# A change to a kernel

A Trainium2 kernel in raw Bass. Each change is traced through the code before it is run; then its result is given, and at the end why.

## The inputs

From the reference program:

~~~python
D_MODEL = 1024
BATCH = 1
SEQ = 1024
DEPTH = 1
CHUNK = 64
EPS = 1e-6
SSM_HEADS = 16
SSM_HEAD_DIM = 64
SSM_D_INNER = SSM_HEADS * SSM_HEAD_DIM
SSM_GROUPS = 2
SSM_STATE = 128
SSM_CONV = 4
SSM_XBC = SSM_D_INNER + 2 * SSM_GROUPS * SSM_STATE
GDN_HEADS = 8
GDN_DK = 128
GDN_DV = 128
GDN_KEY = GDN_HEADS * GDN_DK
GDN_VAL = GDN_HEADS * GDN_DV
GDN_CONV = 4
GDN_QKV = 2 * GDN_KEY + GDN_VAL
D_FF = 4 * D_MODEL
FFN_CONV = 3
PLE_DIM = 256
IN_SIZES = (SSM_D_INNER, SSM_XBC, SSM_HEADS, GDN_QKV, GDN_VAL, GDN_HEADS, GDN_HEADS, 2 * D_MODEL)
IN_SPLITS = tuple(sum(IN_SIZES[:j + 1]) for j in range(len(IN_SIZES) - 1))
D_IN = sum(IN_SIZES)
kernel_name = 'hybrid_ssd_deltanet_parallel_gated_block'
~~~

The reference program's inputs, by name, type and shape:

~~~text
x: float32 [1, 1024, 1024]
p: float32 [1, 1, 1024, 256]
g_mix_pre: float32 [1, 1024]
w_in: float32 [1, 1024, 8736]
conv_ssm_w: float32 [1, 4, 1536]
conv_ssm_b: float32 [1, 1536]
ssm_dt_bias: float32 [1, 16]
ssm_a_log: float32 [1, 16]
ssm_d: float32 [1, 16]
ssm_norm_g: float32 [1, 1024]
conv_gdn_w: float32 [1, 4, 3072]
gdn_dt_bias: float32 [1, 8]
gdn_a_log: float32 [1, 8]
gdn_norm_g: float32 [1, 128]
w_br_ssm: float32 [1, 1024, 1024]
w_br_gdn: float32 [1, 1024, 1024]
w_out: float32 [1, 1024, 1024]
g_mix_post: float32 [1, 1024]
g_ffn_pre: float32 [1, 1024]
w_ffn_gate: float32 [1, 1024, 4096]
w_ffn_up: float32 [1, 1024, 4096]
conv_ffn_w: float32 [1, 3, 4096]
conv_ffn_b: float32 [1, 4096]
w_ffn_down: float32 [1, 4096, 1024]
g_ffn_post: float32 [1, 1024]
w_ple_gate: float32 [1, 1024, 1024]
w_ple_proj: float32 [1, 256, 1024]
g_ple_post: float32 [1, 1024]
~~~

## The kernel

This version passes the check below. Parts that the changes do not touch are left out, as marked.

~~~python
import numpy as np
import concourse.bass as bass
from concourse import mybir
from concourse.alu_op_type import AluOpType as ALU
from contextlib import ExitStack
D_MODEL, SEQ = 1024, 1024
P = 128
KD = D_MODEL // P
NCH = SEQ // P
SSM_HEADS, SSM_HEAD_DIM, SSM_GROUPS = 16, 64, 2
HPG = SSM_HEADS // SSM_GROUPS
GDN_HEADS, GDN_DK = 8, 128
PLE_DIM = 256
D_FF = 4096
EPS = 1e-6
XBC_T, QKV_T, Z_T, GATE_T, MG_T = 12, 24, 8, 8, 16
# ... lines 17 to 24 left out
N_SPILL = 68
FFN_GROUPS = D_FF // (2 * P)
NBUF = 4
BIG = 1.0e30
TM_DT, TM_CUM, TM_EXP, TM_BETA, TM_WD, TM_LAST, N_TM = range(7)
N_LEVEL = 7
def hybrid_block_kernel(nc, x, p, g_mix_pre, w_in, conv_ssm_w, conv_ssm_b, ssm_dt_bias, ssm_a_log, ssm_d, ssm_norm_g,
# ... lines 32 to 40 left out
    x_cm = scratch("x_cm", [KD, P, SEQ])
    p_cm = scratch("p_cm", [2, P, SEQ])
    x1_cm = scratch("x1_cm", [KD, P, SEQ])
# ... lines 44 to 47 left out
    def sb(name, shape, dt=f32, c=None):
        return (c or ctx).enter_context(nc.sbuf_tensor(name, shape, dt))
    def sem(name):
        return ctx.enter_context(nc.semaphore(name))
    w_raw = sb("w_raw", [P, 2, 2048])
    w_hi = sb("w_hi", [P, 2, 1024], f32r)
    w_lo = sb("w_lo", [P, 2, 1024], f32r)
    ident = sb("ident", [P, P])
    ones = sb("ones", [P, P])
    eps_t = sb("eps_t", [P, 1])
# ... lines 58 to 68 left out
    def pcol(name, i=0):
        return par_f[:, PR[name] + i:PR[name] + i + 1]
    def pcol_at(name, i, it, per):
        return par_f[:, ds(it * per + (PR[name] + i), 1)]
    ps = ctx.enter_context(nc.psum_tensor("ps", [P, 8, 512], f32))
    def buf(b):
        return ps[:, 2 * b:2 * b + 2, :].rearrange("p a n -> p (a n)")
# ... lines 76 to 86 left out
    sub = ExitStack()
# ... lines 88 to 93 left out
    sub = ExitStack()
# ... lines 95 to 130 left out
    ph2.close()
    ph12.close()
    ph3 = ExitStack()
    act_hi3 = sb("act_hi3", [P, KD, SEQ], f32r, ph3)
    act_lo3 = sb("act_lo3", [P, KD, SEQ], f32r, ph3)
    tile3 = sb("tile3", [P, KD, SEQ], f32, ph3)
    ring3 = sb("ring3", [P, 2, SEQ], f32, ph3)
# ... lines 138 to 146 stand in the diff
    f_lo = sb("f_lo", [P, 2, 2, SEQ], f32r, sub)
    fa = sb("fa", [P, 2, SEQ], f32, sub)
    xin3 = sb("xin3", [P, SEQ + 4], f32, sub)
    sub.close()
# ... lines 151 to 159 stand in the diff
    p_rows = p.rearrange("l o (t q) d -> q (l o t) d", q=P)
    out_rows = out.rearrange("o (t q) d -> (o t) q d", q=P)
    w_in_k = w_in.rearrange("l (k q) n -> q (l k) n", q=P)
    spill_c = spill.rearrange("j q t -> q j t")
    def weights_k(w):
        return w.rearrange("l (k q) n -> q (l k) n", q=P)
# ... lines 166 to 175 left out
    unit_begun = sem("unit_begun")
    pool_met, dve_met = sem("pool_met"), sem("dve_met")
    split_done = sem("split_done")
    tile_done = [sem(f"tile_done{i}") for i in range(NBUF)]
    tile_free = [sem(f"tile_free{i}") for i in range(NBUF)]
    norm_sq = sem("norm_sq")
    norm_sum = sem("norm_sum")
    pads_done = sem("pads_done")
    norm_rs = sem("norm_rs")
    norm_h = sem("norm_h")
    hi_done = sem("hi_done")
    lo_done = sem("lo_done")
# ... lines 188 to 201 left out
        sem(n) for n in ("state_zero", "iota_done", "xd_ready", "xcd_ready", "inv_init", "s_ssm_dec", "s_gdn_dec"))
    xt_done, bt_done, vt_done, kt_done, nt_done, yt_done, ot_done = (
        sem(n) for n in ("xt_done", "bt_done", "vt_done", "kt_done", "nt_done", "yt_done", "ot_done"))
    sc_done, qk_sum, gram_mm, diag_done, off_done, st_done, yssq_done = (
        sem(n) for n in ("sc_done", "qk_sum", "gram_mm", "diag_done", "off_done", "st_done", "yssq_done"))
    prod_done, upd_mm, ks_done, qs_done, vn_done, o_done, ds_done = (
        sem(n) for n in ("prod_done", "upd_mm", "ks_done", "qs_done", "vn_done", "o_done", "ds_done"))
    qk_sq, qk_rs, dec_exp, b_copied, prod_copied, vn_copied, ysq_done, yrs_done, osq_done, orst_done = (
        sem(n) for n in ("qk_sq", "qk_rs", "dec_exp", "b_copied", "prod_copied", "vn_copied", "ysq_done", "yrs_done",
                         "osq_done", "orst_done"))
    cs_ready, x_scaled, v_scaled, qk_normed, k_scaled, m_ready, gram_done = (
        sem(n) for n in ("cs_ready", "x_scaled", "v_scaled", "qk_normed", "k_scaled", "m_ready", "gram_done"))
    mask_step, y_sum, s_ssm_new, y_mid, y_out, inv_step = (
        sem(n) for n in ("mask_step", "y_sum", "s_ssm_new", "y_mid", "y_out", "inv_step"))
    r_step, qs_scaled, s_gdn_new, o_sum, o_ssq, o_normed, yg_out = (
        sem(n) for n in ("r_step", "qs_scaled", "s_gdn_new", "o_sum", "o_ssq", "o_normed", "yg_out"))
    y_c = y_cm.rearrange("j q t -> q j t")
    N_CONST, N_PARAM_DMA = 15, 14
    def branch_weights(which, n):
        return weights_k((w_br_ssm, w_br_gdn)[which])[:, :, n * 256:(n + 1) * 256]
    y_in, mg_in, res_in, res4_in, out_kept = (
        [sem(f"{n}{i}") for i in range(2)] for n in ("y_in", "mg_in", "res_in", "res4_in", "out_kept"))
# ... lines 224 to 229 stand in the diff
    U_SMALL, U_PROJ = 0, 1
    O_PAR, O_X, O_P, O_NORM0, O_SMALL = 0, 1, 9, 11, 12
    O_XBC = 13
# ... lines 233 to 237 left out
    O_MG = O_GATE + GATE_T
    O_BRS = O_MG + MG_T
    U_BRS = 1 + N_SPILL
# ... lines 241 to 251 left out
    def uses(o0, n, it=None, per=0):
        c = (o0 + n) // NBUF
        return (o0 + n) % NBUF, c if it is None else it * (per // NBUF) + c
    def wait_tile(eng, o0, n=0, it=None, per=0):
        b, c = uses(o0, n, it, per)
        eng.wait_ge(tile_done[b], c + 1)
        return b
    def wait_buffer(eng, o0, n=0, it=None, per=0):
        b, c = uses(o0, n, it, per)
        if it is not None or c > 0:
            eng.wait_ge(tile_free[b], c)
        return b
    def raw_count(q0, n, it=None, per=0):
# ... lines 265 to 269 left out
    def load_block(eng, src, q0, n, it=None, per=0):
        slot, _ = raw_count(q0, n, it, per)
        if it is None:
            if q0 + n >= 2:
                eng.wait_ge(split_done, 4 * (q0 + n) - 6)
        else:
            eng.wait_ge(split_done, it * (4 * per) + (4 * (q0 + n) - 6))
        eng.dma_start(w_raw[:, slot, :].rearrange("p (k n) -> p k n", k=src.shape[1]), src).then_inc(raw_in[slot], 16)
    def split_unit(pool, u0, n, it=None, per=0, k=KD):
        u = u0 + n
        q = (u + 1) // 2
        slot, half = u % 2, (u + 1) % 2
        if u == 0:
            pool.wait_ge(small_in, 64)
            half = 0
# ... lines 285 to 300 left out
    def pe_unit(pe, u0, o0, n, it=None, per=0, mov=None, ready=None, per_o=None):
        mov_hi, mov_lo = mov
        u = u0 + n
        slot = u % 2
# ... lines 305 to 320 left out
    def pe_norm(pe, o, ring, nth):
        b = wait_buffer(pe, o)
        for k in range(KD):
            pe.wait_ge(norm_sq, KD * nth + k + 1)
            for half in range(2):
                last = nc.tensor.matmul(ps[:, 2 * b + half, :], ones[:, :], ring[:, k % 2, half * 512:half * 512 + 512],
                                        start=(k == 0), stop=(k == KD - 1))
            last.then_inc(norm_sum if k < KD - 1 else tile_done[b], 1)
    def act_norm_factor(act, o, rs, nth):
        b = wait_tile(act, o)
        nc.scalar.activation(rs[:, :], buf(b), ACT.Ln, scale=1.0 / D_MODEL, bias=eps_t[:, 0:1]).then_inc(tile_free[b], 1)
        act.wait_ge(tile_free[b], uses(o, 0)[1] + 1)
        nc.scalar.activation(rs[:, :], rs[:, :], ACT.Exp, scale=-0.5).then_inc(norm_rs, 1)
    def act_norm(act, o, src, ring, rs, nth, ready=None):
# ... lines 335 to 341 left out
    def dve_scale_split(dve, gname, src, ring, rs, hi, lo, nth, base):
        def low(k):
            dve.wait_ge(hi_done, base + k + 1)
            nc.vector.tensor_tensor(lo[:, k, :], ring[:, k % 2, :], hi[:, k, :].bitcast(f32), ALU.subtract).then_inc(lo_done, 1)
        dve.wait_ge(norm_rs, nth + 1)
        for k in range(KD):
            if k >= 2:
                dve.wait_ge(lo_done, base + k - 1)
            nc.vector.scalar_tensor_tensor(out=ring[:, k % 2, :], in0=src[:, k, :], scalar=pcol(gname, k), in1=rs[:, :],
                                           op0=ALU.mult, op1=ALU.mult).then_inc(norm_h, 1)
            if k >= 1:
                low(k - 1)
        low(KD - 1)
    HEAD_SP, HEAD_L, TM_SRC, TM_END = 14, 15, 2, 3
    def head_softplus(dve):
        v, step = nc.vector, [0]
# ... lines 358 to 722 left out
        v, step = nc.vector, [0]
# ... lines 724 to 737 left out
    def dve_mixer(dve):
# ... lines 739 to 757 left out
        with dve.Fori(0, NCH) as c:
# ... lines 759 to 824 left out
            for lv in range(1, N_LEVEL):
                for batch in range(2):
                    base = 4 * (lv - 1) + 2 * batch if lv < N_LEVEL - 1 else 4 * (lv - 1) + batch - 1
# ... lines 828 to 863 left out
            for batch in range(2):
# ... lines 865 to 867 left out
                v.tensor_tensor(s_gdn[:, h, :], hd(bank(batch), HA), s_gdn[:, h, :], ALU.add).then_inc(s_gdn_new, 1)
                after(dve, o_done, c * 2 + (batch + 1))
                v.tensor_tensor(qs[:, h, :], hd(bank(6 + batch), HA), qs[:, h, :], ALU.add).then_inc(o_sum, 1)
# ... lines 871 to 906 stand in the diff
    L_Y, L_MIX, L_FFN, L_X2 = KD, 3 * KD, 4 * KD, 5 * KD
    def sp_tail(sp):
        blocks = [2]
        def next_block():
            if blocks[0] < len(branch_blocks):
                load_block(sp, branch_blocks[blocks[0]], Q_BRS, blocks[0])
                blocks[0] += 1
        after(sp, ys_kept, 16 * NCH)
        after(sp, yg_kept, 16 * (NCH + 1))
        for which in range(2):
            for k in range(KD):
                i = which * KD + k
                if k >= 2 or which:
                    sp.wait_ge(lo_done, L_Y + i - 1)
                sp.dma_start(ring3[:, k % 2, :], y_cm[i][:, P * which:P * which + SEQ]).then_inc(y_in[k % 2], 16)
            for j in range(8):
                i = which * 8 + j
                if j % 2 == 0:
                    next_block()
# ... lines 926 to 987 stand in the diff
        wh, wl = (w[:, slot, :].rearrange("p (k n) -> p k n", k=2) for w in (w_hi, w_lo))
        for n in range(4):
            b = wait_buffer(pe, o, n, it, po)
            for k in range(2):
                for half in range(2):
                    dst = ps[:, 2 * b + half, :]
                    c = slice(half * 512, half * 512 + 512)
                    first = nc.tensor.matmul(dst, wh[:, k, n * P:(n + 1) * P], mov_hi[:, k, c], start=(k == 0), stop=False)
                    if n == 0 and k == 0 and half == 0:
                        first.then_inc(unit_begun, 1)
                    nc.tensor.matmul(dst, wh[:, k, n * P:(n + 1) * P], mov_lo[:, k, c], start=False, stop=False)
                    last = nc.tensor.matmul(dst, wl[:, k, n * P:(n + 1) * P], mov_hi[:, k, c], start=False, stop=(k == 1))
# ... lines 1000 to 1041 stand in the diff
            if which:
                b = wait_tile(act, O_BRG - 1)
            for k in range(KD):
                act.wait_ge(y_in[k % 2], 16 * (4 * which + k // 2 + 1))
                a(act_hi3[:, k, :], ring3[:, k % 2, :], ACT.Copy, scale=1.0 if which else pcol("ssm_norm_g", k)).then_inc(hi_done, 1)
        b = wait_tile(act, O_WO - 1)
# ... lines 1048 to 1069 stand in the diff
                t = 2 * g + i
                act.wait_ge(fconv, at_it(it, 12, 3 * t + 3))
                a(fa[:, i, :], fa[:, i, :], ACT.Gelu_apprx_tanh).then_inc(gelu_done, 1)
            for i in range(2):
                b, c = uses(o, 2 + i, it, PO)
                act.wait_ge(tile_free[b], c + 1)
# ... lines 1076 to 1132 stand in the diff
                hi = act_hi3[:, k, :].bitcast(f32)
                if which:
                    v.tensor_tensor(act_lo3[:, k, :], ring3[:, k % 2, :], hi, ALU.subtract).then_inc(lo_done, 1)
                else:
                    v.scalar_tensor_tensor(out=act_lo3[:, k, :], in0=ring3[:, k % 2, :], scalar=pcol("ssm_norm_g", k), in1=hi,
                                           op0=ALU.mult, op1=ALU.subtract).then_inc(lo_done, 1)
            for j in range(8):
                b = wait_tile(dve, (O_BRS, O_BRG)[which], j)
# ... lines 1141 to 1146 left out
                else:
                    if j >= 2:
                        dve.wait_ge(mixed, KD + j - 1)
                    v.tensor_tensor(sq3[:, j % 2, :], buf(b), mg3[:, j % 2, :], ALU.mult).then_inc(tile_free[b], 1)
                    dve.wait_ge(tile_free[b], uses(O_BRG, j)[1] + 1)
                    nc.vector.sem_inc(gated, 1)
                    v.tensor_tensor(tile3[:, j, :], tile3[:, j, :], sq3[:, j % 2, :], ALU.add).then_inc(mixed, 1)
# ... lines 1154 to 1165 stand in the diff
        def gu(it, g, u, q, o):
            for i in range(2):
                t = 2 * g + i
                def col_of(name, n):
                    return pcol(name, n) if it is None else pcol_at(name, n, it, 4)
                b = wait_tile(dve, o, i, it, PO)
                if it is not None or t > 0:
# ... lines 1173 to 1181 left out
            for i in range(2):
# ... lines 1183 to 1185 left out
                if it is not None or g > 0:
                    dve.wait_ge(f_lo_done, at_it(it, 4, t - 1))
                v.tensor_tensor(ring3[:, i, :], buf(b), fa[:, i, :], ALU.mult).then_inc(tile_free[b], 1)
            for i in range(2):
                t = 2 * g + i
                dve.wait_ge(f_hi_done, at_it(it, 4, t + 1))
                v.tensor_tensor(f_lo[:, g % 2, i, :], ring3[:, i, :], f_hi[:, g % 2, i, :].bitcast(f32), ALU.subtract).then_inc(f_lo_done, 1)
        def dn(it, g, u, q, o):
# ... lines 1194 to 1243 stand in the diff
            if t >= 2:
                b, c = uses(O_X, t - 2)
                sp.wait_ge(tile_done[b], c + 1)
            sp.dma_start(xrow[:, t % 2, :], x_rows[t]).then_inc(x_in[t % 2], 16)
# ... lines 1248 to 1254 left out
        for kind, col, tiles, j0, o0 in PROJ:
            def load(it, n):
                if n % 2 == 0:
                    c0 = col + P * n
                    src = w_in_k[:, :, c0:c0 + 2 * P] if it is None else w_in_k[:, :, ds(it * (4 * P) + c0, 2 * P)]
# ... lines 1260 to 1264 left out
    def _(pool):
# ... lines 1266 to 1275 left out
        for m, op, base, fill in ((ident, ALU.not_equal, 0, 1.0), (tri, ALU.is_ge, 0, 0.0), (m_incl, ALU.is_ge, 0, -BIG),
                                  (m_strict, ALU.is_gt, 0, -BIG)):
# ... lines 1278 to 1281 left out
        for kind, col, tiles, j0, o0 in PROJ:
# ... lines 1283 to 1286 left out
    def _(pe):
# ... lines 1288 to 1306 left out
        mov = (act_hi, act_lo)
        pe_unit(pe, U_SMALL, O_SMALL, 0, mov=mov, ready=(lo_done, 0))
        for kind, col, tiles, j0, o0 in PROJ:
# ... lines 1310 to 1351 left out
        for half in range(2):
            v = ssm_d.rearrange("o (k two) -> two (o k)", two=2)[half:half + 1, :]
            act.dma_start(d_ch[64 * half:64 * half + 64, :], v.broadcast_to([64, KD]), allow_slow_non_contiguous=True).then_inc(params_in, 16)
        for row, n, bias, a_log in ((ROW_DT, SSM_HEADS, ssm_dt_bias, ssm_a_log), (ROW_A, GDN_HEADS, gdn_dt_bias, gdn_a_log),
                                    (ROW_U, GDN_HEADS, gdn_dt_bias, gdn_a_log)):
# ... lines 1357 to 1389 left out
        for kind, col, tiles, j0, o0 in PROJ:
# ... lines 1391 to 1439 left out
        for kind, col, tiles, j0, o0 in PROJ:
# ... lines 1441 to 1490 left out
~~~

## The check

Each version is built for the chip and then run in the instruction-level simulator with its race detector on. The run must end, and the outputs must be finite and agree with the reference within bounds. A version can fail by a data race, a semaphore race, a deadlock, NaN or inf, wrong values, a read of memory that it has not written, or a refusal by the build. The simulator fills memory that was never written with NaN and refuses most reads of bytes that still belong to an earlier tile.

## Change 1, to the kernel above

~~~diff
--- before.py
+++ after.py
@@ -138,9 +138,9 @@
     sub = ExitStack()
     mg3 = sb("mg3", [P, 2, SEQ], f32, sub)
     sq3 = sb("sq3", [P, 2, SEQ], f32, sub)
-    res3 = sb("res3", [P, 2, SEQ], f32, sub)
+    res3 = sb("res3", [P, KD, SEQ], f32, sub)
     rs3 = sb("rs3", [P, SEQ], f32, sub)
-    acc3 = sb("acc3", [P, SEQ], f32, sub)
+    acc3 = sb("acc3", [P, 2, SEQ], f32, sub)
     sub.close()
     sub = ExitStack()
     f_hi = sb("f_hi", [P, 2, 2, SEQ], f32r, sub)
@@ -151,9 +151,15 @@
     sub = ExitStack()
     pj = sb("pj", [P, KD, SEQ], f32, sub)
     fa_again = sb("fa_again", [P, 2, SEQ], f32, sub)
-    p_hi4 = sb("p_hi4", [P, 2, SEQ], f32r, sub)
-    p_lo4 = sb("p_lo4", [P, 2, SEQ], f32r, sub)
+    rs4 = sb("rs4", [P, SEQ + 4], f32, sub)
     res4 = sb("res4", [P, 2, SEQ], f32, sub)
+    sub_p = ExitStack()
+    p_hi4 = sb("p_hi4", [P, 2, SEQ], f32r, sub_p)
+    p_lo4 = sb("p_lo4", [P, 2, SEQ], f32r, sub_p)
+    sub_p.close()
+    sub_p = ExitStack()
+    out_st = sb("out_st", [P, 2, SEQ], f32, sub_p)
+    sub_p.close()
     sub.close()
     ph3.close()
     x_rows = x.rearrange("o (t q) d -> (o t) q d", q=P)
@@ -224,6 +230,7 @@
     p4_in, x1_kept = sem("p4_in"), sem("x1_kept")
     gated, mixed, acc_done, x1_step, x2_step, e_done, fin_step = (
         sem(n) for n in ("gated", "mixed", "acc_done", "x1_step", "x2_step", "e_done", "fin_step"))
+    late_sum, late_ln = sem("late_sum"), sem("late_ln")
     sq_done, gelu_done, f_hi_done, p_hi_done, fconv, f_lo_done, p_lo_done = (
         sem(n) for n in ("sq_done", "gelu_done", "f_hi_done", "p_hi_done", "fconv", "f_lo_done", "p_lo_done"))
     block = ctx.enter_context(nc.Block())
@@ -871,36 +878,64 @@
         out_sums(NCH)
         out_scale(NCH)
         out_gate(NCH)
-    U_BRG, U_WO, U_FFN = U_BRS + 8, U_BRS + 16, U_BRS + 24
+    HALF = SEQ // 2
+    U_BRG, U_WO, U_F0 = U_BRS + 8, U_BRS + 16, U_BRS + 32
+    U_F1 = U_F0 + 8
     Q_BRS = 1 + N_SPILL // 2
-    Q_FFN = Q_BRS + 12
+    Q_F0 = Q_BRS + 16
+    Q_F1 = Q_F0 + 4
     O_BRG, O_WO = O_BRS + 8, O_BRS + 16
-    O_N1 = O_WO + 8
-    O_N2 = O_N1 + 1
-    O_FFN = O_N2 + 1
+    O_WO_PAIR = [[O_WO + i for i in (0, 1, 2, 3)], [O_WO + i for i in (4, 6, 7, 9)]]
+    O_N1, O_N2 = O_WO + 5, O_WO + 8
+    O_F0 = O_WO + 10
+    O_F1 = O_F0 + 4
     FFN_ITERS = (FFN_GROUPS - 2) // 2
     GU_U, DN_U, GU_Q, DN_Q, GU_O, DN_O = 4, 2, 2, 1, 4, 8
-    U_LOOP, Q_LOOP, O_LOOP = U_FFN + 2 * GU_U + DN_U, Q_FFN + 2 * GU_Q + DN_Q, O_FFN + 2 * GU_O + DN_O
+    U_LOOP, Q_LOOP, O_LOOP = U_F1 + GU_U + DN_U, Q_F1 + GU_Q + DN_Q, O_F1 + GU_O + DN_O
     PU, PQ, PO = 2 * (GU_U + DN_U), 2 * (GU_Q + DN_Q), 2 * (GU_O + DN_O)
     U_LAST, Q_LAST, O_LAST = U_LOOP + FFN_ITERS * PU, Q_LOOP + FFN_ITERS * PQ, O_LOOP + FFN_ITERS * PO
-    O_N3 = O_LAST + DN_O
-    U_PP, Q_PP, O_PP = U_LAST + DN_U, Q_LAST + DN_Q, O_N3 + 1
-    U_PG, Q_PG, O_PG = U_PP + 2, Q_PP + 1, O_PP + 8
-    O_N4 = O_PG + 8
-    O_OUT = O_N4 + 1
+    O_LAST_PAIR = [[O_LAST + i for i in (0, 1, 2, 3)], [O_LAST + i for i in (4, 5, 7, 8)]]
+    U_PP, Q_PP, O_PP = U_LAST + DN_U, Q_LAST + DN_Q, O_LAST + 9
+    O_PP_TILE = [O_PP + i for i in (0, 1, 3, 4, 5, 6, 7, 8)]
+    O_N3 = [O_LAST + 6, O_PP + 2]
+    U_PG, Q_PG, O_PG = U_PP + 2, Q_PP + 1, O_PP + 9
+    O_PG_PAIR = [[O_PG + i for i in (0, 1, 2, 3)], [O_PG + i for i in (4, 6, 7, 12)]]
+    O_N4 = [O_PG + 5, O_PG + 13]
+    O_OUT = [O_PG + i for i in (8, 9, 10, 11, 14, 15, 16, 17)]
     def at_it(it, per, const):
         return const if it is None else it * per + const
-    def ffn_steps(eng, gate_up, down):
-        gate_up(None, 0, U_FFN, Q_FFN, O_FFN)
-        gate_up(None, 1, U_FFN + GU_U, Q_FFN + GU_Q, O_FFN + GU_O)
-        down(None, 0, U_FFN + 2 * GU_U, Q_FFN + 2 * GU_Q, O_FFN + 2 * GU_O)
+    def in_half(h):
+        return slice(h * HALF, h * HALF + HALF)
+    def pair_of(t, h, m):
+        return t[:, 2 * m:2 * m + 2, in_half(h)]
+    def by_two(ap):
+        return ap.rearrange("p (a n) -> p a n", a=2)
+    SQUARES = [("n1", 0, 0), ("n1", 0, 1), ("n1", 0, 2), ("n1", 0, 3), ("n1", 1, 0), ("n1", 1, 1),
+               ("n2", 0, 0), ("n2", 0, 1), ("n2", 0, 2), ("n2", 0, 3), ("n1", 1, 2), ("n1", 1, 3),
+               ("n2", 1, 0), ("n2", 1, 1), ("n2", 1, 2), ("n2", 1, 3)] + \
+        [(name, h, m) for name in ("n3", "n4") for h in range(2) for m in range(4)]
+    ADDED = [s for s in SQUARES if s[2]]
+    RS_COUNT = {("n1", 0): 2, ("n2", 0): 3, ("n1", 1): 4, ("n2", 1): 5, ("n3", 0): 6, ("n3", 1): 7, ("n4", 0): 8, ("n4", 1): 9}
+    STEP = {"S0": 1, "S1": 2, "S2": 3, "S3": 4, "A0": 5, "S4": 6, "S5": 7, "A1": 8, "S6": 9, "S7": 10, "A2": 11, "A3": 12}
+    def acc_of(name, h):
+        return {"n1": mg3, "n2": acc3, "n3": fa, "n4": fa}[name][:, h, :]
+    def squares_of(name):
+        return sq3 if name in ("n1", "n2") else ring3
+    def rs_of(name, h):
+        return (rs3 if name in ("n1", "n2") else rs4)[:, in_half(h)]
+    def adds_before(name, h):
+        return ADDED.index((name, h, 3)) + 1
+    def ffn_steps(eng, first, gate_up, down):
+        first()
+        gate_up(None, 1, U_F1, Q_F1, O_F1)
+        down(None, 0, U_F1 + GU_U, Q_F1 + GU_Q, O_F1 + GU_O)
         with eng.Fori(0, FFN_ITERS) as it:
             for i in range(2):
                 u, q, o = U_LOOP + i * PU // 2, Q_LOOP + i * PQ // 2, O_LOOP + i * PO // 2
                 gate_up(it, 2 + i, u, q, o)
                 down(it, 1 + i, u + GU_U, q + GU_Q, o + GU_O)
-    branch_blocks = [branch_weights(w, n) for w in range(2) for n in range(4)] + \
-        [weights_k(w_out)[:, :, n * 256:(n + 1) * 256] for n in range(4)]
+    wo_blocks = [weights_k(w_out)[:, :, n * 256:(n + 1) * 256] for n in range(4)]
+    branch_blocks = [branch_weights(w, n) for w in range(2) for n in range(4)] + wo_blocks + wo_blocks
     w_gate_k, w_up_k, w_pg_k = weights_k(w_ffn_gate), weights_k(w_ffn_up), weights_k(w_ple_gate)
     w_down_k = w_ffn_down.rearrange("l (g k q) n -> g q (l k) n", k=2, q=P)
     w_pp_k = weights_k(w_ple_proj)
@@ -926,62 +961,86 @@
                 if i >= 2:
                     sp.wait_ge(gated, i - 1)
                 sp.dma_start(mg3[:, j % 2, :], spill[J_MG + i]).then_inc(mg_in[j % 2], 16)
+        sp.dma_start(res3[:, :, :], x_cm.rearrange("k q t -> q k t")).then_inc(res_in[0], 16)
         while blocks[0] < len(branch_blocks):
             next_block()
+        def first_load():
+            for n in range(4):
+                load_block(sp, (w_gate_k, w_up_k)[n % 2][:, :, 0:256], Q_F0, n)
         def gu_load(it, g, u, q, o):
             for i, w in enumerate((w_gate_k, w_up_k)):
                 c0 = 256 * g
                 src = w[:, :, c0:c0 + 256] if it is None else w[:, :, ds(it * 512 + c0, 256)]
                 load_block(sp, src, q, i, it, PQ)
-            if it is None and g == 0:
-                for k in range(KD):
-                    if k >= 2:
-                        sp.wait_ge(x1_step, 2 * (k - 1))
-                    sp.dma_start(res3[:, k % 2, :], x_cm[k]).then_inc(res_in[k % 2], 16)
         def dn_load(it, g, u, q, o):
             src = w_down_k[g] if it is None else w_down_k[ds(it * 2 + g, 1)].rearrange("g q k n -> (g q) k n")
             load_block(sp, src, q, 0, it, PQ)
-        ffn_steps(sp, gu_load, dn_load)
+        ffn_steps(sp, first_load, gu_load, dn_load)
         sp.dma_start(res4[:, :, :], p_cm.rearrange("k q t -> q k t")).then_inc(p4_in, 16)
         dn_load(None, FFN_GROUPS - 1, U_LAST, Q_LAST, O_LAST)
         load_block(sp, w_pp_k, Q_PP, 0)
-        for k in range(KD):
-            sp.wait_ge(p_lo_done, 2)
-            sp.wait_ge(x1_kept, 16)
-            if k >= 2:
-                sp.wait_ge(x2_step, 2 * (k - 1))
-            sp.dma_start(res4[:, k % 2, :], x1_cm[k]).then_inc(res4_in[k % 2], 16)
-        for n in range(4):
-            load_block(sp, w_pg_k[:, :, n * 256:(n + 1) * 256], Q_PG, n)
+        load_block(sp, w_pg_k[:, :, 0:256], Q_PG, 0)
+        def x1_load(h, m):
+            i = 4 * h + m
+            if i < 2:
+                sp.wait_ge(p_lo_done, 2)
+                sp.wait_ge(x1_kept, 32)
+            else:
+                sp.wait_ge(x2_step, 12 * ((i - 2) // 4) + STEP[f"A{(i - 2) % 4}"])
+            sp.dma_start(by_two(res4[:, i % 2, :]), x1_cm[2 * m:2 * m + 2, :, in_half(h)].rearrange("k q t -> q k t")
+                         ).then_inc(res4_in[i % 2], 16)
+        x1_load(0, 0)
+        x1_load(0, 1)
+        load_block(sp, w_pg_k[:, :, 256:512], Q_PG, 1)
+        for i in range(2, 8):
+            x1_load(i // 4, i % 4)
+        for n in range(2, 8):
+            load_block(sp, w_pg_k[:, :, (n % 4) * 256:(n % 4 + 1) * 256], Q_PG, n)
         for t in range(NCH):
-            b, c = uses(O_OUT, t)
+            b, c = uses(O_OUT[t], 0)
             sp.wait_ge(tile_free[b], c + 1)
-            sp.dma_start(out_rows[t], ring3[:, t % 2, :]).then_inc(out_kept[t % 2], 16)
+            sp.dma_start(out_rows[t], out_st[:, t % 2, :]).then_inc(out_kept[t % 2], 16)
         for i in range(2):
             sp.wait_ge(out_kept[i], 16 * (NCH // 2))
         sp.wait_ge(xt_kept, 16)
         sp.wait_ge(pt_kept, 16)
     def pool_tail(pool):
-        for n in range(1, 24):
+        for n in range(1, 32):
             split_unit(pool, U_BRS, n)
+        def first_split():
+            for n in range(8):
+                split_unit(pool, U_F0, n)
         def gu_split(it, g, u, q, o):
             for n in range(GU_U):
                 split_unit(pool, u, n, it, PU)
         def dn_split(it, g, u, q, o):
             for n in range(DN_U):
                 split_unit(pool, u, n, it, PU, k=2)
-        ffn_steps(pool, gu_split, dn_split)
+        ffn_steps(pool, first_split, gu_split, dn_split)
         dn_split(None, FFN_GROUPS - 1, U_LAST, Q_LAST, O_LAST)
         for n in range(2):
             split_unit(pool, U_PP, n, k=2)
-        for n in range(8):
+        for n in range(16):
             split_unit(pool, U_PG, n)
-    def pe_sum(pe, o, acc, nth):
-        b = wait_buffer(pe, o)
-        pe.wait_ge(acc_done, KD * (nth + 1))
-        for half in range(2):
-            last = nc.tensor.matmul(ps[:, 2 * b + half, :], ones[:, :], acc[:, half * 512:half * 512 + 512], start=True, stop=True)
-        last.then_inc(tile_done[b], 1)
+    def pe_half(pe, u, dst, half, mov, lo_from=None):
+        slot = u % 2
+        pe.wait_ge(split_done, 2 * u + 2)
+        for k in range(KD):
+            if lo_from is not None:
+                pe.wait_ge(lo_done, lo_from(k))
+            wh, wl = (w[:, slot, k * P:(k + 1) * P] for w in (w_hi, w_lo))
+            first = nc.tensor.matmul(dst, wh, mov[0][:, k, in_half(half)], start=(k == 0), stop=False)
+            if k == 0:
+                first.then_inc(unit_begun, 1)
+            nc.tensor.matmul(dst, wh, mov[1][:, k, in_half(half)], start=False, stop=False)
+            last = nc.tensor.matmul(dst, wl, mov[0][:, k, in_half(half)], start=False, stop=(k == KD - 1))
+        return last
+    def pe_sum(pe, dst, name, h):
+        pe.wait_ge(acc_done, adds_before(name, h))
+        acc = acc_of(name, h)
+        for i in range(2):
+            last = nc.tensor.matmul(dst, ones[:, :], acc[:, in_half(i)], start=(i == 0), stop=(i == 1))
+        return last
     def pe_short(pe, u, o, it, pu, po, mov_hi, mov_lo):
         slot = u % 2
         pe.wait_ge(split_done, at_it(it, 2 * pu, 2 * u + 2))
@@ -1000,42 +1059,142 @@
             last.then_inc(tile_done[b], 1)
     def pe_tail(pe):
         mov = (act_hi3, act_lo3)
-        for u0, o0, base in ((U_BRS, O_BRS, L_Y), (U_BRG, O_BRG, L_Y + KD), (U_WO, O_WO, L_MIX)):
+        for u0, o0, base in ((U_BRS, O_BRS, L_Y), (U_BRG, O_BRG, L_Y + KD)):
             with pe.Fori(0, 2) as it:
                 for n in range(4):
                     pe_unit(pe, u0, o0, n, it, 4, mov=mov, ready=(lo_done, base) if n == 0 else None)
-        pe_sum(pe, O_N1, acc3, 0)
-        pe_norm(pe, O_N2, sq3, 1)
+        def lone_sum(o, name, h):
+            b = wait_buffer(pe, o)
+            pe_sum(pe, ps[:, 2 * b, :], name, h).then_inc(tile_done[b], 1)
+        def wo_pair(h, m):
+            b = wait_buffer(pe, O_WO_PAIR[h][m])
+            for i in range(2):
+                last = pe_half(pe, U_WO + 8 * h + 2 * m + i, ps[:, 2 * b + i, :], h, mov,
+                               (lambda k: L_MIX + k + 1) if h + m + i == 0 else None)
+            last.then_inc(tile_done[b], 1)
+        for m in range(4):
+            wo_pair(0, m)
+        wo_pair(1, 0)
+        lone_sum(O_N1, "n1", 0)
+        wo_pair(1, 1)
+        wo_pair(1, 2)
+        lone_sum(O_N2, "n2", 0)
+        wo_pair(1, 3)
+        def first_gu():
+            bufs = [wait_buffer(pe, O_F0, n) for n in range(4)]
+            for n in range(4):
+                pe_half(pe, U_F0 + n, ps[:, 2 * bufs[n], :], 0, mov, (lambda k: L_FFN + k // 2 + 1) if n == 0 else None)
+                if n == 0:
+                    pe_sum(pe, ps[:, 2 * bufs[3] + 1, :], "n1", 1).then_inc(late_sum, 1)
+            pe_sum(pe, ps[:, 2 * bufs[2] + 1, :], "n2", 1).then_inc(late_sum, 1)
+            for n in range(4):
+                if n >= 2:
+                    pe.wait_ge(late_ln, 4 - n)
+                if n == 2:
+                    pe.wait_ge(late_ln, 2)
+                last = pe_half(pe, U_F0 + 4 + n, ps[:, 2 * bufs[n] + 1, :], 1, mov,
+                               (lambda k: L_FFN + 4 + k // 2 + 1) if n == 0 else None)
+                last.then_inc(tile_done[bufs[n]], 1)
         def gu(it, g, u, q, o):
             for n in range(GU_U):
-                first = it is None and g == 0 and n == 0
-                pe_unit(pe, u, o, n, it, PU, mov=mov, ready=(lo_done, L_FFN) if first else None, per_o=PO)
+                pe_unit(pe, u, o, n, it, PU, mov=mov, per_o=PO)
         def dn(it, g, u, q, o):
             pe.wait_ge(f_lo_done, at_it(it, 4, 2 * g + 2))
             for n in range(DN_U):
                 pe_short(pe, u + n, o + 4 * n, it, PU, PO, f_hi[:, g % 2], f_lo[:, g % 2])
-        ffn_steps(pe, gu, dn)
-        dn(None, FFN_GROUPS - 1, U_LAST, Q_LAST, O_LAST)
-        pe_sum(pe, O_N3, fa[:, 0, :], 1)
+        ffn_steps(pe, first_gu, gu, dn)
+        def last_dn_pair(h, m):
+            g = FFN_GROUPS - 1
+            u = U_LAST + m // 2
+            b = wait_buffer(pe, O_LAST_PAIR[h][m])
+            pe.wait_ge(split_done, 2 * u + 2)
+            wh, wl = (w[:, u % 2, :].rearrange("p (k n) -> p k n", k=2) for w in (w_hi, w_lo))
+            fh, fl = f_hi[:, g % 2], f_lo[:, g % 2]
+            for i in range(2):
+                dst = ps[:, 2 * b + i, :]
+                c = slice((2 * m + i) % 4 * P, (2 * m + i) % 4 * P + P)
+                for k in range(2):
+                    first = nc.tensor.matmul(dst, wh[:, k, c], fh[:, k, in_half(h)], start=(k == 0), stop=False)
+                    if h == 0 and m == 0 and i == 0 and k == 0:
+                        first.then_inc(unit_begun, 1)
+                    mid = nc.tensor.matmul(dst, wh[:, k, c], fl[:, k, in_half(h)], start=False, stop=False)
+                    last = nc.tensor.matmul(dst, wl[:, k, c], fh[:, k, in_half(h)], start=False, stop=(k == 1))
+            last.then_inc(tile_done[b], 1)
+        pe.wait_ge(f_lo_done, D_FF // P)
+        for m in range(4):
+            last_dn_pair(0, m)
+        last_dn_pair(1, 0)
+        last_dn_pair(1, 1)
+        pe.wait_ge(tile_done[uses(O_LAST_PAIR[1][1], 0)[0]], uses(O_LAST_PAIR[1][1], 0)[1] + 1)
+        pe.sem_inc(unit_begun, 1)
+        lone_sum(O_N3[0], "n3", 0)
+        last_dn_pair(1, 2)
+        last_dn_pair(1, 3)
         pe.wait_ge(p_lo_done, 2)
-        for n in range(2):
-            pe_short(pe, U_PP + n, O_PP + 4 * n, None, 0, 0, p_hi4, p_lo4)
-        with pe.Fori(0, 2) as it:
-            for n in range(4):
-                pe_unit(pe, U_PG, O_PG, n, it, 4, mov=mov, ready=(lo_done, L_X2) if n == 0 else None)
-        pe_sum(pe, O_N4, fa[:, 0, :], 2)
-        pe.wait_ge(fin_step, 2 * KD)
-        for t in range(NCH):
-            b = wait_buffer(pe, O_OUT, t)
-            for k in range(KD):
-                last = nc.tensor.transpose(buf(b)[:, k * P:(k + 1) * P], pj[:, k, t * P:(t + 1) * P], ident[:, :])
+        for j in range(8):
+            u = U_PP + j // 4
+            b = wait_buffer(pe, O_PP_TILE[j])
+            pe.wait_ge(split_done, 2 * u + 2)
+            wh, wl = (w[:, u % 2, :].rearrange("p (k n) -> p k n", k=2) for w in (w_hi, w_lo))
+            c = slice(j % 4 * P, j % 4 * P + P)
+            for k in range(2):
+                for half in range(2):
+                    dst = ps[:, 2 * b + half, :]
+                    first = nc.tensor.matmul(dst, wh[:, k, c], p_hi4[:, k, in_half(half)], start=(k == 0), stop=False)
+                    if j % 4 == 0 and k == 0 and half == 0:
+                        first.then_inc(unit_begun, 1)
+                    nc.tensor.matmul(dst, wh[:, k, c], p_lo4[:, k, in_half(half)], start=False, stop=False)
+                    last = nc.tensor.matmul(dst, wl[:, k, c], p_hi4[:, k, in_half(half)], start=False, stop=(k == 1))
             last.then_inc(tile_done[b], 1)
-    def act_square(act, nth, j, src, ring):
-        if j >= 2:
-            act.wait_ge(acc_done, KD * nth + j - 1)
-        nc.scalar.activation(ring[:, j % 2, :], src, ACT.Square).then_inc(sq_done, 1)
+            if j == 1:
+                lone_sum(O_N3[1], "n3", 1)
+        def pg_pair(h, m):
+            b = wait_buffer(pe, O_PG_PAIR[h][m])
+            for i in range(2):
+                last = pe_half(pe, U_PG + 8 * h + 2 * m + i, ps[:, 2 * b + i, :], h, mov,
+                               (lambda k: L_X2 + 4 * h + k // 2 + 1) if m + i == 0 else None)
+            last.then_inc(tile_done[b], 1)
+        def out_transposes(h):
+            pe.wait_ge(fin_step, 12 * (h + 1))
+            for t in range(4 * h, 4 * h + 4):
+                b = wait_buffer(pe, O_OUT[t])
+                for k in range(KD):
+                    last = nc.tensor.transpose(buf(b)[:, k * P:(k + 1) * P], pj[:, k, t * P:(t + 1) * P], ident[:, :])
+                last.then_inc(tile_done[b], 1)
+        for m in range(4):
+            pg_pair(0, m)
+        pg_pair(1, 0)
+        lone_sum(O_N4[0], "n4", 0)
+        pg_pair(1, 1)
+        pg_pair(1, 2)
+        out_transposes(0)
+        pg_pair(1, 3)
+        lone_sum(O_N4[1], "n4", 1)
+        out_transposes(1)
     def act_tail(act):
         a = nc.scalar.activation
+        def square(name, h, m, src):
+            if m == 0:
+                dst = acc_of(name, h)
+            else:
+                i = ADDED.index((name, h, m))
+                if i >= 2:
+                    act.wait_ge(acc_done, i - 1)
+                dst = squares_of(name)[:, i % 2, :]
+            a(by_two(dst), src, ACT.Square).then_inc(sq_done, 1)
+        def factor(name, h, o):
+            b = wait_tile(act, o)
+            rs = rs_of(name, h)
+            a(rs, ps[:, 2 * b, :], ACT.Ln, scale=1.0 / D_MODEL, bias=eps_t[:, 0:1]).then_inc(tile_free[b], 1)
+            act.wait_ge(tile_free[b], uses(o, 0)[1] + 1)
+            a(rs, rs, ACT.Exp, scale=-0.5).then_inc(norm_rs, 1)
+        def late_factor(name, nth):
+            b, _ = uses(O_F0, 3 - nth)
+            rs = rs_of(name, 1)
+            act.wait_ge(late_sum, nth + 1)
+            a(rs, ps[:, 2 * b + 1, :], ACT.Ln, scale=1.0 / D_MODEL, bias=eps_t[:, 0:1]).then_inc(late_ln, 1)
+            act.wait_ge(late_ln, nth + 1)
+            a(rs, rs, ACT.Exp, scale=-0.5).then_inc(norm_rs, 1)
         after(act, ys_kept, 16 * NCH)
         after(act, yg_kept, 16 * (NCH + 1))
         for which in range(2):
@@ -1048,22 +1207,36 @@
         for k in range(KD):
             act.wait_ge(mixed, KD + k + 1)
             a(act_hi3[:, k, :], tile3[:, k, :], ACT.Copy).then_inc(hi_done, 1)
-        for j in range(8):
-            b = wait_tile(act, O_WO, j)
-            act.wait_ge(lo_done, L_MIX + KD)
-            act_square(act, 0, j, buf(b), sq3)
-            a(tile3[:, j, :], buf(b), ACT.Copy).then_inc(tile_free[b], 1)
-        act_norm_factor(act, O_N1, rs3, 1)
-        for k in range(KD):
-            if k >= 2:
-                act.wait_ge(norm_sum, KD - 1 + k - 1)
-            act.wait_ge(x1_step, 2 * k + 2)
-            a(sq3[:, k % 2, :], tile3[:, k, :], ACT.Square).then_inc(norm_sq, 1)
-        act.dma_start(x1_cm.rearrange("k q t -> q k t"), tile3[:, :, :]).then_inc(x1_kept, 16)
-        act_norm_factor(act, O_N2, rs3, 2)
-        for k in range(KD):
-            act.wait_ge(norm_h, KD + k + 1)
-            a(act_hi3[:, k, :], ring3[:, k % 2, :], ACT.Copy).then_inc(hi_done, 1)
+        def wo_out(h, m):
+            o = O_WO_PAIR[h][m]
+            b = wait_tile(act, o)
+            if h + m == 0:
+                act.wait_ge(lo_done, L_MIX + KD)
+            square("n1", h, m, by_two(buf(b)))
+            a(pair_of(tile3, h, m), by_two(buf(b)), ACT.Copy).then_inc(tile_free[b], 1)
+        def x1_squares(h):
+            for m in range(4):
+                act.wait_ge(x1_step, 12 * h + STEP[f"A{m}"])
+                square("n2", h, m, pair_of(tile3, h, m))
+            act.dma_start(x1_cm[:, :, in_half(h)].rearrange("k q t -> q k t"), tile3[:, :, in_half(h)]).then_inc(x1_kept, 16)
+        def h_highs(h):
+            for m in range(4):
+                act.wait_ge(norm_h, KD + 8 * h + 2 * m + 2)
+                a(pair_of(act_hi3, h, m), by_two(ring3[:, m % 2, :]), ACT.Copy).then_inc(hi_done, 1)
+        for m in range(4):
+            wo_out(0, m)
+        wo_out(1, 0)
+        factor("n1", 0, O_N1)
+        wo_out(1, 1)
+        x1_squares(0)
+        wo_out(1, 2)
+        factor("n2", 0, O_N2)
+        h_highs(0)
+        wo_out(1, 3)
+        late_factor("n1", 0)
+        x1_squares(1)
+        late_factor("n2", 1)
+        h_highs(1)
         act.wait_ge(lo_done, L_FFN + KD)
         def gu(it, g, u, q, o):
             for i in range(2):
@@ -1076,57 +1249,88 @@
                 if it is not None or g >= 2:
                     wait_tile(act, o - 1, 0, it, PO)
                 a(f_hi[:, g % 2, i, :], ring3[:, i, :], ACT.Copy).then_inc(f_hi_done, 1)
-        ffn_steps(act, gu, lambda *_: None)
+        ffn_steps(act, lambda: gu(None, 0, U_F0, Q_F0, O_F0), gu, lambda *_: None)
         act.wait_ge(p4_in, 16)
         for k in range(2):
             a(p_hi4[:, k, :], res4[:, k, :], ACT.Copy).then_inc(p_hi_done, 1)
         act.wait_ge(f_lo_done, D_FF // P)
-        for j in range(8):
-            b, c = uses(O_LAST, j)
+        def dn_square(h, m):
+            b, c = uses(O_LAST_PAIR[h][m], 0)
             act.wait_ge(tile_free[b], c + 1)
-            act_square(act, 1, j, tile3[:, j, :], ring3)
-        act_norm_factor(act, O_N3, fa[:, 1, :], 3)
-        for k in range(KD):
-            b = wait_tile(act, O_PP, k)
-            a(pj[:, k, :], buf(b), ACT.Copy).then_inc(tile_free[b], 1)
-            act.wait_ge(x2_step, 2 * k + 2)
-            a(act_hi3[:, k, :], tile3[:, k, :], ACT.Copy).then_inc(hi_done, 1)
-        for j in range(8):
-            if j >= 2:
-                act.wait_ge(e_done, j - 1)
+            square("n3", h, m, pair_of(tile3, h, m))
+        def pp_out(j):
+            b = wait_tile(act, O_PP_TILE[j])
+            a(pj[:, j, :], buf(b), ACT.Copy).then_inc(tile_free[b], 1)
+        def x2_high(h, m):
+            act.wait_ge(x2_step, 12 * h + STEP[f"A{m}"])
+            a(pair_of(act_hi3, h, m), pair_of(tile3, h, m), ACT.Copy).then_inc(hi_done, 1)
+        for m in range(4):
+            dn_square(0, m)
+        dn_square(1, 0)
+        dn_square(1, 1)
+        factor("n3", 0, O_N3[0])
+        dn_square(1, 2)
+        dn_square(1, 3)
+        pp_out(0)
+        pp_out(1)
+        factor("n3", 1, O_N3[1])
+        pp_out(2)
+        x2_high(0, 0)
+        pp_out(3)
+        x2_high(0, 1)
+        pp_out(4)
+        x2_high(0, 2)
+        x2_high(0, 3)
+        for j in range(5, 8):
+            pp_out(j)
+        for m in range(4):
+            x2_high(1, m)
+        def pg_out(h, m):
+            i = 4 * h + m
+            if i >= 2:
+                act.wait_ge(e_done, i - 1)
             else:
-                act.wait_ge(x2_step, 2 * KD)
-            b = wait_tile(act, O_PG, j)
-            a(res4[:, j % 2, :], buf(b), ACT.Sigmoid).then_inc(tile_free[b], 1)
-            if j >= 1:
-                act.wait_ge(e_done, j)
-                act_square(act, 2, j - 1, pj[:, j - 1, :], ring3)
-        act.wait_ge(e_done, 8)
-        act_square(act, 2, 7, pj[:, 7, :], ring3)
-        act_norm_factor(act, O_N4, fa[:, 1, :], 4)
-        for t in range(NCH):
-            if t % 2:
-                continue
+                act.wait_ge(x2_step, 24)
+            b = wait_tile(act, O_PG_PAIR[h][m])
+            a(res4[:, i % 2, :], buf(b), ACT.Sigmoid).then_inc(tile_free[b], 1)
+            act.wait_ge(e_done, i + 1)
+            square("n4", h, m, pair_of(pj, h, m))
+        def out_copy(t):
             if t >= 2:
-                act.wait_ge(out_kept[t % 2], 16 * (t // 2))
-            b = wait_tile(act, O_OUT, t)
-            a(ring3[:, t % 2, :], buf(b), ACT.Copy).then_inc(tile_free[b], 1)
-    def dve_square_sum(dve, nth, j, ring, acc):
-        dve.wait_ge(sq_done, KD * nth + j + 1)
-        if j == 0:
-            nc.vector.tensor_copy(acc, ring[:, 0, :]).then_inc(acc_done, 1)
-        else:
-            dve.wait_ge(acc_done, KD * nth + j)
-            nc.vector.tensor_tensor(acc, acc, ring[:, j % 2, :], ALU.add).then_inc(acc_done, 1)
-    def dve_residual(dve, gname, rs, res, res_sem, step):
-        for k in range(KD):
-            nc.vector.scalar_tensor_tensor(out=tile3[:, k, :], in0=tile3[:, k, :], scalar=pcol(gname, k), in1=rs,
-                                           op0=ALU.mult, op1=ALU.mult).then_inc(step, 1)
-            dve.wait_ge(step, 2 * k + 1)
-            dve.wait_ge(res_sem[k % 2], 16 * (k // 2 + 1))
-            nc.vector.tensor_tensor(tile3[:, k, :], tile3[:, k, :], res[:, k % 2, :], ALU.add).then_inc(step, 1)
+                act.wait_ge(out_kept[0], 16 * (t // 2))
+            b = wait_tile(act, O_OUT[t])
+            a(out_st[:, 0, :], buf(b), ACT.Copy).then_inc(tile_free[b], 1)
+        for m in range(4):
+            pg_out(0, m)
+        pg_out(1, 0)
+        factor("n4", 0, O_N4[0])
+        pg_out(1, 1)
+        pg_out(1, 2)
+        out_copy(0)
+        out_copy(2)
+        pg_out(1, 3)
+        factor("n4", 1, O_N4[1])
+        out_copy(4)
+        out_copy(6)
     def dve_tail(dve):
         v = nc.vector
+        def square_sum(name, h, m):
+            i = ADDED.index((name, h, m))
+            acc = acc_of(name, h)
+            dve.wait_ge(sq_done, SQUARES.index((name, h, m)) + 1)
+            if m > 1:
+                dve.wait_ge(acc_done, i)
+            v.tensor_tensor(acc, acc, squares_of(name)[:, i % 2, :], ALU.add).then_inc(acc_done, 1)
+        def scale_add(t, gname, rs, h, step, add):
+            dve.wait_ge(norm_rs, RS_COUNT[rs, h])
+            for k in range(KD):
+                v.scalar_tensor_tensor(out=t[:, k, in_half(h)], in0=t[:, k, in_half(h)], scalar=pcol(gname, k),
+                                       in1=rs_of(rs, h), op0=ALU.mult, op1=ALU.mult).then_inc(step, 1)
+                if k in (3, 5, 7):
+                    dve.wait_ge(step, 12 * h + STEP[f"S{k - 2}"])
+                    add(h, (k - 3) // 2, 12 * h)
+            dve.wait_ge(step, 12 * h + STEP["S7"])
+            add(h, 3, 12 * h)
         for which in range(2):
             for k in range(KD):
                 dve.wait_ge(hi_done, L_Y + KD * which + k + 1)
@@ -1154,12 +1358,43 @@
         for k in range(KD):
             dve.wait_ge(hi_done, L_MIX + k + 1)
             v.tensor_tensor(act_lo3[:, k, :], tile3[:, k, :], act_hi3[:, k, :].bitcast(f32), ALU.subtract).then_inc(lo_done, 1)
-        for j in range(8):
-            dve_square_sum(dve, 0, j, sq3, acc3[:, :])
-        dve.wait_ge(norm_rs, 2)
-        dve.wait_ge(tile_free[uses(O_WO, 7)[0]], uses(O_WO, 7)[1] + 1)
-        dve_residual(dve, "g_mix_post", rs3[:, :], res3, res_in, x1_step)
-        dve_scale_split(dve, "g_ffn_pre", tile3, ring3, rs3, act_hi3, act_lo3, 2, L_FFN)
+        def x1_add(h, m, base):
+            dve.wait_ge(res_in[0], 16)
+            v.tensor_tensor(pair_of(tile3, h, m), pair_of(tile3, h, m), pair_of(res3, h, m), ALU.add).then_inc(x1_step, 1)
+        def out_norm(h):
+            b, c = uses(O_WO_PAIR[h][3], 0)
+            dve.wait_ge(tile_free[b], c + 1)
+            scale_add(tile3, "g_mix_post", "n1", h, x1_step, x1_add)
+        def h_low(h, m):
+            dve.wait_ge(hi_done, L_FFN + 4 * h + m + 1)
+            v.tensor_tensor(pair_of(act_lo3, h, m), by_two(ring3[:, m % 2, :]), pair_of(act_hi3, h, m).bitcast(f32),
+                            ALU.subtract).then_inc(lo_done, 1)
+        def ffn_norm(h):
+            dve.wait_ge(norm_rs, RS_COUNT["n2", h])
+            for m in range(4):
+                if m >= 2:
+                    dve.wait_ge(lo_done, L_FFN + 4 * h + m - 1)
+                for i in range(2):
+                    v.scalar_tensor_tensor(out=ring3[:, m % 2, in_half(i)], in0=tile3[:, 2 * m + i, in_half(h)],
+                                           scalar=pcol("g_ffn_pre", 2 * m + i), in1=rs_of("n2", h),
+                                           op0=ALU.mult, op1=ALU.mult).then_inc(norm_h, 1)
+                if m >= 1:
+                    h_low(h, m - 1)
+            h_low(h, 3)
+        for m in range(1, 4):
+            square_sum("n1", 0, m)
+        out_norm(0)
+        square_sum("n1", 1, 1)
+        for m in range(1, 4):
+            square_sum("n2", 0, m)
+        square_sum("n1", 1, 2)
+        ffn_norm(0)
+        square_sum("n1", 1, 3)
+        out_norm(1)
+        for m in range(1, 4):
+            square_sum("n2", 1, m)
+        dve.wait_ge(lo_done, L_FFN + 4)
+        ffn_norm(1)
         dve.wait_ge(lo_done, L_FFN + KD)
         v.memset(xin3[:, 0:2], 0.0).then_inc(pads_done, 1)
         dve.wait_ge(pads_done, 3)
@@ -1194,50 +1429,58 @@
             for j in range(8):
                 b = wait_tile(dve, o, j, it, PO)
                 if it is None and g == 0:
-                    dve.wait_ge(x1_kept, 16)
+                    dve.wait_ge(x1_kept, 32)
                     v.tensor_copy(tile3[:, j, :], buf(b)).then_inc(tile_free[b], 1)
                 else:
                     v.tensor_tensor(tile3[:, j, :], buf(b), tile3[:, j, :], ALU.add).then_inc(tile_free[b], 1)
-        ffn_steps(dve, gu, dn)
+        ffn_steps(dve, lambda: gu(None, 0, U_F0, Q_F0, O_F0), gu, dn)
         for k in range(2):
             dve.wait_ge(p_hi_done, k + 1)
             v.tensor_tensor(p_lo4[:, k, :], res4[:, k, :], p_hi4[:, k, :].bitcast(f32), ALU.subtract).then_inc(p_lo_done, 1)
-        for j in range(8):
-            b = wait_tile(dve, O_LAST, j)
-            v.tensor_tensor(tile3[:, j, :], buf(b), tile3[:, j, :], ALU.add).then_inc(tile_free[b], 1)
-            if j >= 1:
-                dve_square_sum(dve, 1, j - 1, ring3, fa[:, 0, :])
-        dve_square_sum(dve, 1, 7, ring3, fa[:, 0, :])
-        dve.wait_ge(norm_rs, 4)
-        for k in range(KD):
-            v.scalar_tensor_tensor(out=tile3[:, k, :], in0=tile3[:, k, :], scalar=pcol("g_ffn_post", k), in1=fa[:, 1, :],
-                                   op0=ALU.mult, op1=ALU.mult).then_inc(x2_step, 1)
-            dve.wait_ge(x2_step, 2 * k + 1)
-            dve.wait_ge(res4_in[k % 2], 16 * (k // 2 + 1))
-            v.tensor_tensor(tile3[:, k, :], tile3[:, k, :], res4[:, k % 2, :], ALU.add).then_inc(x2_step, 1)
-            if k >= 1:
-                dve.wait_ge(hi_done, L_X2 + k)
-                v.tensor_tensor(act_lo3[:, k - 1, :], tile3[:, k - 1, :], act_hi3[:, k - 1, :].bitcast(f32), ALU.subtract).then_inc(lo_done, 1)
-        dve.wait_ge(hi_done, L_X2 + KD)
-        v.tensor_tensor(act_lo3[:, 7, :], tile3[:, 7, :], act_hi3[:, 7, :].bitcast(f32), ALU.subtract).then_inc(lo_done, 1)
-        for j in range(8):
-            b, c = uses(O_PG, j)
+        def dn_add(h, m):
+            b = wait_tile(dve, O_LAST_PAIR[h][m])
+            v.tensor_tensor(pair_of(tile3, h, m), by_two(buf(b)), pair_of(tile3, h, m), ALU.add).then_inc(tile_free[b], 1)
+        for h in range(2):
+            for m in range(4):
+                dn_add(h, m)
+                if m >= 2:
+                    square_sum("n3", h, m - 1)
+            square_sum("n3", h, 3)
+        def x2_add(h, m, base):
+            i = 4 * h + m
+            dve.wait_ge(res4_in[i % 2], 16 * (i // 2 + 1))
+            v.tensor_tensor(pair_of(tile3, h, m), pair_of(tile3, h, m), by_two(res4[:, i % 2, :]), ALU.add).then_inc(x2_step, 1)
+        for h in range(2):
+            scale_add(tile3, "g_ffn_post", "n3", h, x2_step, x2_add)
+            for m in range(4):
+                dve.wait_ge(hi_done, L_X2 + 4 * h + m + 1)
+                v.tensor_tensor(pair_of(act_lo3, h, m), pair_of(tile3, h, m), pair_of(act_hi3, h, m).bitcast(f32),
+                                ALU.subtract).then_inc(lo_done, 1)
+        def e_gate(h, m):
+            b, c = uses(O_PG_PAIR[h][m], 0)
             dve.wait_ge(tile_free[b], c + 1)
-            v.tensor_tensor(pj[:, j, :], pj[:, j, :], res4[:, j % 2, :], ALU.mult).then_inc(e_done, 1)
-            if j >= 1:
-                dve_square_sum(dve, 2, j - 1, ring3, fa[:, 0, :])
-        dve_square_sum(dve, 2, 7, ring3, fa[:, 0, :])
-        dve.wait_ge(norm_rs, 5)
-        for k in range(KD):
-            v.scalar_tensor_tensor(out=pj[:, k, :], in0=pj[:, k, :], scalar=pcol("g_ple_post", k), in1=fa[:, 1, :],
-                                   op0=ALU.mult, op1=ALU.mult).then_inc(fin_step, 1)
-            dve.wait_ge(fin_step, 2 * k + 1)
-            v.tensor_tensor(pj[:, k, :], pj[:, k, :], tile3[:, k, :], ALU.add).then_inc(fin_step, 1)
-        for t in range(1, NCH, 2):
+            v.tensor_tensor(pair_of(pj, h, m), pair_of(pj, h, m), by_two(res4[:, m % 2, :]), ALU.mult).then_inc(e_done, 1)
+            if m >= 1:
+                square_sum("n4", h, m)
+        def fin_add(h, m, base):
+            v.tensor_tensor(pair_of(pj, h, m), pair_of(pj, h, m), pair_of(tile3, h, m), ALU.add).then_inc(fin_step, 1)
+        def out_copy(t):
             if t >= 2:
                 dve.wait_ge(out_kept[1], 16 * (t // 2))
-            b = wait_tile(dve, O_OUT, t)
-            v.tensor_copy(ring3[:, 1, :], buf(b)).then_inc(tile_free[b], 1)
+            b = wait_tile(dve, O_OUT[t])
+            v.tensor_copy(out_st[:, 1, :], buf(b)).then_inc(tile_free[b], 1)
+        for m in range(4):
+            e_gate(0, m)
+        e_gate(1, 0)
+        e_gate(1, 1)
+        scale_add(pj, "g_ple_post", "n4", 0, fin_step, fin_add)
+        e_gate(1, 2)
+        out_copy(1)
+        out_copy(3)
+        e_gate(1, 3)
+        scale_add(pj, "g_ple_post", "n4", 1, fin_step, fin_add)
+        out_copy(5)
+        out_copy(7)
     @block.sync
     def _(sp):
         for t in range(NCH):
~~~

### Trace

1. Hunks in order.
 - SBUF: `res3` grows to 8 rows, `acc3` to 2. `rs4` [P, SEQ+4] is new, and `out_st` overlays `p_hi4`.
 - Semaphores: `late_sum` and `late_ln` are new.
 - Numbering: U/Q/O constants, half and pair helpers, SQUARES/ADDED/RS_COUNT/STEP.
 - SP: one `res3` load, second copies of the w_out, first-group and w_ple_gate blocks, half-wide `x1_load`.
 - Pool: 31, 8 and 16 splits.
 - PE: `pe_half`, `pe_sum`, pairs per token half, sums inside `first_gu`, transposes per half.
 - ACT and DVE: the same split, with per-half norms and adds.

2. Space, in rows of 4096 B. `ph3` fixed: 8+8+8+2 = 26. Sub 1: 2+2+8+1+2 = 15. Sub 2: 11 rows + 16 B. Sub 3: 8+2+1+2+4 = 17 rows + 16 B (16 before). Printed sum: 43·4096+16 = 176144, weights 32768, `ident`/`ones`/`eps_t` 1028, together 209940 B. The limit is about 208 KiB, leaving about 2,900 B for lines 58 to 68. Those are left out, so the total cannot be formed; this stays a risk.

3. Overlays. `fa_again` spans rows 8–10, exactly `fa`. `rs4` starts at row 10, exactly `xin3`, with the same +16 B, so `res4` starts past both. `pj` covers `f_hi` and `f_lo`. Is `pj` written while PE reads `f_hi`? `pp_out` waits for a PP tile, which PE issues after the last down pair, and matmuls complete in program order. `out_st` covers `p_hi4`, whose last PE read precedes the transposes that `out_copy` waits for.

4. Units. U_BRS = 69, U_WO = 85, U_F0 = 101, U_F1 = 109, U_LOOP = 115. Q_BRS = 35, Q_F0 = 51, Q_F1 = 55, Q_LOOP = 58. With `q = (u + 1) // 2`, 101→51 and 115→58, agreeing. Pool splits 8+8+16 = 32 units, the first outside this range. Blocks: 8+4+4 = 16.

5. Tile order on PE. WO: 0–3, 4, N1=5, 6, 7, N2=8, 9, then O_F0=+10. Last down: 0–5, N3=6, 7, 8. PP: 0, 1, N3=2, 3–8. PG: 0–4, N4=5, 6, 7, outputs 8–11, 12, N4=13, outputs 14–17. Issue order equals numbering throughout, so tile counts stay one per use.

6. Squares. ACT emits n1/0 m0–3, n1/1 m0–1, n2/0 m0–3, n1/1 m2–3, n2/1: the SQUARES order. DVE adds indices 0–2, 3, 4–6, 7, 8, 9–11: the ADDED order. Slot reuse at i=5 waits acc_done 4, meaning adds 0–3 are finished, so slot 1 (i=3) is free. `pe_sum` waits 3, 7, 9, 12, then 15, 18, 21, 24. Both 512-column halves of the accumulator enter one bank, giving all eight channel tiles.

7. `first_gu`. Buffers +10..+13 need tiles +6..+9 free; +9 is freed by `wo_out(1,3)`, after `h_highs(0)`. Does that cycle? `h_highs(0)` needs only `ffn_norm(0)`, which DVE runs before `square_sum("n1",1,3)`. The n1 sum goes to bank 1 of buffer 3, the n2 sum to bank 1 of buffer 2; ACT uses `uses(O_F0, 3 - nth)`, the same two. PE overwrites them only after `late_ln` 2 (n=2) and 1 (n=3, already met). Other PE writes meanwhile hit other banks, so no collision arises.

8. Half overwrites. `h_highs(0)` writes columns 0–511 of `act_hi3` while PE may be on `wo_pair(1,·)`, which reads `in_half(1)`. Half 0 pairs were finished before ACT read them. `h_highs(1)` follows `wo_out(1,3)`, which waits for `wo_pair(1,3)`, the last reader of half 1. `ring3` on the second half is guarded by `dve.wait_ge(lo_done, L_FFN + 4)`.

9. `scale_add`. Increments run S0–S3, A0=5, S4, S5, A1=8, S6, S7, A2=11, A3=12. At k=3 the wait is S1=2 before adding tiles 0 and 1; at k=7 S5=7 before add 2; last S7=10. Every in-place read has its wait. norm_rs is 1 before, then n1/0=2, n2/0=3, n1/1=4, n2/1=5, n3=6,7, n4=8,9: ACT's order.

10. `res3` load. It comes after the `gated` waits, so DVE is deep in the second branch stage. Rows 4–12 cover neither `mg3` nor `sq3`. The lines ordering `x_cm`'s store and the older phase's buffers are left out. `f_lo`, `fa` and `xin3` overwrite `res3` after both `out_norm` calls, ordered through x1_step, ACT, norm_rs and DVE.

11. Last down projection. Both units stay in their two slots for both halves. Does Pool overwrite U_LAST early? The begin mark of U_LAST+1 is delayed: PE waits tile_done of pair (1,1), then `pe.sem_inc(unit_begun, 1)`. The Trainium skill warns that a sequencer increment can fire before the matmul finishes; the explicit wait closes that. U_LAST+1's slot goes to U_PP+1, behind the j=0 matmul, which follows pair (1,3).

12. `x1_load`. Loads 0 and 1 wait p_lo_done 2 and both x1 stores (32, the full total). Load 2 waits x2_step 5, load 5 waits 12 (A3), load 6 waits 17, load 7 waits 20. Each is the add that read the same slot. PG block 1 sits between loads 1 and 2 and needs U_PP+1 split, hence only PP j=0 begun. PG block 2 follows load 7, needing DVE's second half, which needs n3/1 and ACT copies but no PG unit. No cycle.

13. Tail. ACT `pg_out(1,2)` waits e_done 7; DVE gives it after `scale_add(pj, …, 0)`, which needs norm_rs 8, produced before `pg_out(1,1)`. Output tile +11 needs tile +7 free, released by that Sigmoid. `pg_pair(1,3)` at +12 needs `out_copy(0)`; N4[1] at +13 needs `out_copy(1)`; +14 needs `out_copy(2)`, which needs out_kept[0] 16. SP reaches that store after PG block 7, which needs unit 11 split, hence unit 10 (pair (1,1)) begun. DVE's t=3, 5, 7 wait 16, 32, 48. It runs through.

14. `res4` Sigmoid writes start at x2_step 24; slot reuse waits e_done i−1. `fa` as n4 accumulator follows the n3 factor. Operands: `dn_add` has one PSUM input, outputs go to SBUF, DVE never writes PSUM, and each matmul is 512 columns.

15. Weighing. No printed line yields a race, cycle or wrong index. The riskiest access is Pool's refill of U_LAST's slot, closed by the tile_done wait before `pe.sem_inc(unit_begun, 1)`. The remaining doubt is the SBUF total, with about 2,900 B for unseen tensors, and the ordering behind the earlier `res3` load. A pass is forecast.

Verdict before the run: it passes the check (chance of passing: 75 in 100).

### Result

The version passed the check. It also gave the right result on a Trainium2 chip.

## Why change 1 passed

A near version failed with a data race:

~~~text
RaceCondition: Single-core race (core 0)
WRITE(xin3) without proper synchronization with prior op WRITE(res4) that updates p4_in to 16, but this WRITE only waited on p4_in >= 0. The prior op is SDMA packets on HWDGE queue of SP (qSPDynamicHW) engines 0,1,2,3,4,5,6,7,8,9,10,11,12,13,14,15 (#193 on engine 0).
Prior Instruction I-435 :  SP DMACopy out=[dt.float32@res4_set:[[2048, 128], [1024, 2], [1, 1024]]] in=[dt.float32@p_cm_set:[[1024, 128], [131072, 2], [1, 1024]]] queue=qSPDynamicHW mode=Copy oob_is_err=True cce_op=AluOpType.bypass single_packet=False ant_dge_precooked=True  update:S[p4_in]+=16
[cut]
~~~

From that version to this one:

~~~diff
--- before.py
+++ after.py
@@ -152,5 +152,5 @@
     pj = sb("pj", [P, KD, SEQ], f32, sub)
     fa_again = sb("fa_again", [P, 2, SEQ], f32, sub)
-    rs4 = sb("rs4", [P, SEQ], f32, sub)
+    rs4 = sb("rs4", [P, SEQ + 4], f32, sub)
     res4 = sb("res4", [P, 2, SEQ], f32, sub)
     sub_p = ExitStack()
~~~

The tail overlays its scratch on the FFN scratch. In one sub-stack `fa` is followed by `xin3`, `[P, SEQ + 4]`; in the next `fa_again` lands on `fa`, then come `rs4` and `res4`. The line that keeps it right is `rs4 = sb("rs4", [P, SEQ + 4], f32, sub)`: `rs4` covers `xin3` exactly, so `res4` starts past its end.

That matters because SP issues `sp.dma_start(res4[:, :, :], p_cm...).then_inc(p4_in, 16)` right after its FFN block loads, with no wait of its own on DVE being done with `xin3`. The load waits carry only split progress, and Pool's splits appear to follow PE's begun units (the waits of `split_unit` are in lines left out), while DVE may still be convolving in `xin3`.

The near version had `[P, SEQ]`. Its `res4` began 4 floats (16 bytes per partition) before the end of `xin3`. The message names that pair: the `res4` DMA I-435 that updates `p4_in`, and a `WRITE(xin3)` that waited only on `p4_in >= 0`. The rule, that two writes to the same bytes need an order, comes from the message. Which write to `xin3` it was, and on which engine, is cut.

The rest of the change holds through, among others, the `STEP` waits, the `late_ln` waits and the delayed `pe.sem_inc(unit_begun, 1)`.

The trace in hindsight. The forecast was right. Step 3 decided it: "`rs4` starts at row 10, exactly `xin3`, with the same +16 B, so `res4` starts past both". It did not say which unordered access would follow otherwise, and step 15 named another access as the riskiest, although that one is closed as stated.

Step 12 is right at "load 7 waits 20": for i = 7 the wait is 12·((7−2)//4) + STEP["A1"] = 12 + 8 = 20, and load 6 gives 12 + 5 = 17. Recounted too: 43·4096+16 = 176144 and the total 209940, so about 2,900 B remain of about 208 KiB.

The result settles the space doubt of step 2 and the ordering of the `res3` load in step 10, both resting on left-out lines.

To carry over. When scratch of a later phase is overlaid by closing one allocation stack and opening another, check the offsets to the byte, padding included, and check that any buffer a DMA fills early shares no bytes with a tensor still in use, unless the DMA is ordered after that tensor's last use.
